# A change to a kernel

A Trainium2 kernel in raw Bass for eight cores. Each change is traced through the code before it is run; then its result is given, and at the end why.

## The inputs

From the reference program:

~~~python
D_MODEL = 1024
BATCH = 1
SEQ = 2048
DEPTH = 1
D_MIX = D_MODEL
D_CONV = D_MIX // 2
CONV_KERNEL = 31
D_GLA_V = D_MIX - D_CONV
D_GLA_K = D_GLA_V // 2
GLA_HEADS = 4
HEAD_K = D_GLA_K // GLA_HEADS
HEAD_V = D_GLA_V // GLA_HEADS
GATE_RANK = 16
GATE_TAU = 16.0
CHUNK = 64
D_FF = ((8 * D_MODEL + 3 * 256 - 1) // (3 * 256)) * 256
D_IN = 2 * D_CONV + 2 * D_GLA_K + 2 * D_GLA_V + GATE_RANK
EPS = 1e-6
kernel_name = "hybrid_conv_gla_adaln_block"
_drawn_inputs = setup_inputs
def setup_inputs(seed: int = 0) -> dict:
    key = jax.random.key(seed)
    ks = jax.random.split(key, 20)
    f32 = jnp.float32
    def nrm(k, shape, scale):
        return jax.random.normal(k, shape, f32) * scale
    return {
        "x": nrm(ks[0], (BATCH, SEQ, D_MODEL), 1.0),
        "c": nrm(ks[1], (BATCH, D_MODEL), 1.0),
        "w_ada": nrm(ks[2], (DEPTH, D_MODEL, 6 * D_MODEL), D_MODEL ** -0.5),
        "b_ada": nrm(ks[3], (DEPTH, 6 * D_MODEL), 0.02),
        "g_mix": 1.0 + nrm(ks[4], (DEPTH, D_MODEL), 0.02),
        "w_in": nrm(ks[5], (DEPTH, D_MODEL, D_IN), D_MODEL ** -0.5),
        "conv_w": nrm(ks[6], (DEPTH, CONV_KERNEL, D_CONV), CONV_KERNEL ** -0.5),
        "conv_b": nrm(ks[7], (DEPTH, D_CONV), 0.02),
        "ln_g": 1.0 + nrm(ks[8], (DEPTH, D_CONV), 0.02),
        "ln_b": nrm(ks[9], (DEPTH, D_CONV), 0.02),
        "w_a2": nrm(ks[10], (DEPTH, GATE_RANK, D_GLA_K), GATE_RANK ** -0.5),
        "b_a2": nrm(ks[11], (DEPTH, D_GLA_K), 0.02),
        "gla_norm_g": 1.0 + nrm(ks[12], (DEPTH, HEAD_V), 0.02),
        "w_out": nrm(ks[13], (DEPTH, D_MIX, D_MODEL), D_MIX ** -0.5),
        "g_ffn": 1.0 + nrm(ks[14], (DEPTH, D_MODEL), 0.02),
        "w_ffn_in": nrm(ks[15], (DEPTH, D_MODEL, 2 * D_FF), D_MODEL ** -0.5),
        "w_ffn_out": nrm(ks[16], (DEPTH, D_FF, D_MODEL), D_FF ** -0.5),
        "w_ada_final": nrm(ks[17], (D_MODEL, 2 * D_MODEL), D_MODEL ** -0.5),
        "b_ada_final": nrm(ks[18], (2 * D_MODEL,), 0.02),
        "g_final": 1.0 + nrm(ks[19], (D_MODEL,), 0.02),
    }
def setup_inputs(seed=0):
    import zlib
    import numpy as np
    out = dict(_drawn_inputs(seed))
    spreads = {}
    factors = {'g_mix': 4.868,
     'conv_b': 48.919,
     'ln_g': 64.0,
     'ln_b': 64.0,
     'b_a2': 8.0,
     'gla_norm_g': 8.0,
     'g_ffn': 15.584,
     'g_final': 9.499,
     'b_ada_final': 3.147}
    for name, (base, spread) in spreads.items():
        noise = np.random.default_rng([zlib.crc32(name.encode()), seed]).standard_normal(out[name].shape)
        drawn = base * np.exp(spread * noise) if base else spread * noise
        out[name] = __import__('jax').numpy.asarray(drawn.astype(out[name].dtype))
    for name, factor in factors.items():
        out[name] = (out[name] * factor).astype(out[name].dtype)
    return out
~~~

## The kernel

This version passes the check below. Parts that the changes do not touch are left out, as marked.

~~~python
from contextlib import ExitStack
import numpy as np
import concourse.bass as bass
from concourse import mybir
ALU = mybir.AluOpType
ACT = mybir.ActivationFunctionType
F32 = mybir.dt.float32
F32R = mybir.dt.float32r
U8 = mybir.dt.uint8
CORES = 8
P = 128
EPS = 1e-6
GATE_TAU = 16.0
C = 128
LEVELS = [64, 32, 16, 8, 4, 2, 1]
T, D = 2048, 1024
OWN = T // CORES
NCH = OWN // C
TAPS, DC = 31, 512
HALO = TAPS - 1
TH = HALO + OWN
KD = D // P
CT = DC // P
RANK, DK = 16, 256
KT = DK // P
HV, DV = 512, 128
HEADS = HV // DV
HEAD_K = DK // HEADS
DF = 2816
FT = DF // P
PT = (T - OWN) // P
KA = RANK + DK
A = KT * NCH
W = 1024
RAW = 5
SPLIT = 6
AHEAD = 3
NM = 512
SLOTS0 = 5
L = range(len(LEVELS))
CV, CG, Q = 0, DC, 2 * DC
K, V = Q + DK, Q + 2 * DK
OG = V + HV
AL = OG + HV
FIRST = (["a", "k0", "k1", "q0", "q1"] + [f"{s}{j}" for j in range(CT) for s in ("cg", "cv")]
         + [f"v{i}" for i in range(4)])
EARLIER = [n for i in range(PT + 1) for n in [f"xt{i}"] * (i < PT) + [f"xn{i - 1}"] * (i > 0)]
GATES = [f"og{j}" for j in range(CT)]
WOUT = [f"wo{k}" for k in range(KD)]
FFN = [f"{s}{f}" for f in range(FT) for s in ("ga", "up", "dn")]
STREAM = FIRST + EARLIER + GATES + WOUT + FFN
LAG = 2
USED = list(FIRST)
for _i in range(PT + LAG):
    USED += [f"xt{_i}" if _i < PT else f"og{_i - PT}"] + [f"xn{_i - LAG}"] * (_i >= LAG)
USED += GATES[LAG:] + WOUT
for _f in range(FT + 1):
# ... lines 58 to 64 stand in the diff
GT1_LATE = 1
BESIDE_TILE = {2: [("sc2", 6)], 3: [("sc2", 7)]} | {i: [("gt1", i - 4)] for i in range(4, 4 + KD - GT1_LATE)}
BESIDE_OUT = [("gt1", k) for k in range(KD - GT1_LATE, KD)]
BESIDE_FFN = {m * 6 + j: [(LATE[3 + m], 2 * j), (LATE[3 + m], 2 * j + 1)] for m in range(3) for j in range(KD // 2)}
FREED = ([(n + AHEAD + RAW, s) for n in sorted(BESIDE_OWN) for s in BESIDE_OWN[n]]
         + [(PLACE[f"xn{i}"] + RAW, s) for i in sorted(BESIDE_TILE) for s in BESIDE_TILE[i]]
         + [(PLACE["ga0"], s) for s in BESIDE_OUT]
         + [(PLACE[f"dn{f}"] + 3 + RAW, s) for f in sorted(BESIDE_FFN) for s in BESIDE_FFN[f]])
SUMS = [s for _, s in FREED]
WV_AFTER = ["xn3", "xn5", "xn7", "xn9"]
WV_PART = KD // len(WV_AFTER)
VECS = [("c", KD), ("sh1", KD), ("sc1", KD), ("sh2", KD), ("sc2", KD), ("g_mix", KD), ("g_ffn", KD), ("conv_b", CT),
        ("ln_g", CT), ("ln_b", CT), ("gla_g", 1), ("taps", TAPS * CT)]
COL, NCOL = {}, 0
for _name, _n in VECS:
    COL[_name] = NCOL
    NCOL += _n
class Line:
    def __init__(self, sem, names):
        self.sem, self.names, self.next = sem, list(names), 0
        self.at = {n: i + 1 for i, n in enumerate(self.names)}
    def done(self, instruction, name):
        assert self.names[self.next] == name, (self.names[self.next], name)
        self.next = (self.next + 1) % len(self.names)
        instruction.then_inc(self.sem, 1)
    def wait(self, engine, name, unit=0):
        value = unit * len(self.names) + self.at[name]
        if value > 0:
            engine.wait_ge(self.sem, value)
def build_program():
    nc = bass.Bass("TRN2", target_bir_lowering=False)
    def dram(name, shape, dtype=F32, kind="ExternalInput"):
        return nc.dram_tensor(name, shape, dtype, kind=kind).ap()
    d_vecs = dram("vecs", [P, NCOL])
    d_eye = dram("eye", [P, P])
    d_later = dram("later", [2, P, P])
    d_valid = dram("valid", [P, PT])
    d_a2 = dram("a2", [RANK + 1, DK])
    d_masks = dram("masks", [P, len(LEVELS) * (C // 2)])
    d_xo = dram("xo", [P, KD, TH])
    d_xown = dram("xown", [NCH, P, D])
    d_wka = dram("wka", [P, KD, KA])
    d_wv = dram("wv", [P, KD, HV])
    d_ada = dram("ada", [8, KD, P, D])
    d_rows = dram("rows", [5, P, D])
    d_win = dram("win", [len(FIRST) + len(GATES), P, W])
    d_xt = dram("xt", [PT, P, W])
    d_xn = dram("xn", [PT, P, W])
    d_wout = dram("wout", [KD, P, W])
    d_wfi = dram("wfi", [2 * FT, P, W])
    d_wfo = dram("wfo", [FT, P, W])
    d_out = dram("y", [OWN, D], kind="ExternalOutput")
    def source(name):
        s, i = name.rstrip("0123456789"), int(name.lstrip("abcdefghijklmnopqrstuvwxyz") or 0)
        if name in FIRST:
            return d_win[FIRST.index(name)]
        return {"og": lambda: d_win[len(FIRST) + i], "xt": lambda: d_xt[i], "xn": lambda: d_xn[i],
                "wo": lambda: d_wout[i], "ga": lambda: d_wfi[i], "up": lambda: d_wfi[FT + i],
                "dn": lambda: d_wfo[i]}[s]()
    with ExitStack() as ctx:
        def sem(name):
            return ctx.enter_context(nc.semaphore(name))
        base = (nc.sbuf_base + 63) // 64 * 64
        room = (nc.sbuf_usable_end - base - 64) // 4 * 4
        ctx.enter_context(nc.sbuf_tensor("arena", [P, room // 4], F32))
        class Region:
            end = 0
            def __init__(self, size):
                self.base = self.next = Region.end
                Region.end += (size + 63) // 64 * 64
                self.limit = Region.end
            def restart(self, at=0):
                self.next = self.base + at
                return self
            def put(self, name, shape, dtype=F32):
                size = int(np.prod(shape)) * (1 if dtype == U8 else 4)
                t = nc.alloc_sbuf_tensor_at(name, [P, *shape], dtype, offset=base + self.next)
                self.next += (size + 31) // 32 * 32
                assert self.next <= self.limit, (name, self.next, self.limit)
                return t
# ... lines 145 to 276 left out
        split_hi, split_lo_v, split_lo_p, used = (sem(n) for n in ("split_hi", "split_lo_v", "split_lo_p", "used"))
# ... lines 278 to 292 left out
        PROJ = [n for n in FIRST if n[0] != "v"] + [f"vn{n}" for n in range(NCH)]
# ... lines 294 to 296 left out
        og_a = Line(sem("og_a"), GATES)
# ... lines 298 to 352 left out
        def split(engine, name):
            if name in BY_POOL:
                engine.wait_ge(split_lo_p, [n for n in STREAM if n in BY_POOL].index(name) + 1)
            else:
                engine.wait_ge(split_lo_v, [n for n in STREAM if n not in BY_POOL].index(name) + 1)
        def through(engine, name):
            engine.wait_ge(used, RELEASED[name])
        def accumulated(engine, line, quarter, last):
            if quarter == QUARTERS[-1]:
                through(engine, last)
            else:
                line.wait(engine, quarter)
        def products(engine, name):
            through(engine, "v3" if name[:2] == "vn" else name)
        block = ctx.enter_context(nc.Block())
        @block.sync
        def _(sp):
            def stream(name):
                n = PLACE[name]
                if n >= RAW:
                    split(sp, STREAM[n - RAW])
                sp.dma_start(raw[:, n % RAW], source(name)).then_inc(loaded[n % RAW], 16)
            def matrices(s):
                m, k = SUMS[s]
                if s >= 2:
                    before = SUMS[s - 2]
                    ada_v.wait(sp, f"{before[0]}{before[1]}")
                sp.dma_start(ada[:, s % 2], d_ada[2 + LATE.index(m), k]).then_inc(ada_in[s % 2], 16)
            sp.dma_start(vecs[:], d_vecs).then_inc(vecs_in, 16)
            sp.dma_start(xo[:], d_xo).then_inc(xo_in, 16)
            for m, name in enumerate(M01):
                for k in range(KD):
                    n = m * KD + k
                    if n >= SLOTS0:
                        before = f"{M01[(n - SLOTS0) // KD]}{(n - SLOTS0) % KD}"
                        m0_v.wait(sp, before)
                    sp.dma_start(ada0[:, n % SLOTS0], d_ada[m, k]).then_inc(ada0_in[n % SLOTS0], 16)
            for n in range(2):
                stream(STREAM[n])
            for to, of in ((eye[:], d_eye), (later[:], d_later[0]), (upto[:], d_later[1]), (valid[:], d_valid),
                           (a2[0:RANK + 1, :], d_a2)):
                sp.dma_start(to, of).then_inc(const_in, 16)
            stream(STREAM[2])
            xn_p.wait(sp, "ss3")
            sp.dma_start(mask_in[:], d_masks).then_inc(masks_in, 16)
            for n in range(3, RAW):
                stream(STREAM[n])
            sp.dma_start(wka[:], d_wka).then_inc(wka_in, 16)
            for s in range(2):
                matrices(s)
            following = 2
            for n in range(RAW, len(STREAM)):
                stream(STREAM[n])
                if STREAM[n] in WV_AFTER:
                    gl_p.wait(sp, f"lev{L[-1]}")
                    part = WV_AFTER.index(STREAM[n])
                    k = slice(part * WV_PART, (part + 1) * WV_PART)
                    sp.dma_start(wv[:, k], d_wv[:, k]).then_inc(wv_in, 16)
                while following < len(SUMS) and FREED[following - 2][0] <= n:
                    matrices(following)
                    following += 1
            assert following == len(SUMS)
            for name, n, columns in (("0", 0, slice(0, D)), ("10", 1, half(0)), ("11", 1, half(1))):
                out_v.wait(sp, name)
                sp.dma_start(d_out[chunk(n), columns], e_out[:, n, columns]).then_inc(out_done, 16)
            sp.wait_ge(out_done, 16 * 3)
        @block.gpsimd
        def _(pool):
            def second_part(name):
                if name not in BY_POOL:
                    return
                n = PLACE[name]
                pool.wait_ge(split_hi, n + 1)
                pool.tensor_tensor(lo[:, n % SPLIT], raw[:, n % RAW], hi[:, n % SPLIT].bitcast(F32),
                                   ALU.subtract).then_inc(split_lo_p, 1)
            zero_p.done(pool.memset(qd[:], 0.0), "qd")
            xn_a.wait(pool, "rstd")
            for k in range(KD):
                xr_p.done(pool.tensor_tensor(xo[:, k], xo[:, k], xrs[:], ALU.mult), f"xr{k}")
            xn_p.wait(pool, "ss3")
            zero_p.done(pool.memset(st[:], 0.0), "st")
# ... lines 434 to 440 stand in the diff
                    zero_p.done(pool.memset(ql[:], 0.0), "ql")
            set_v.wait(pool, "ksum")
            for i in range(PT + LAG):
                if 1 <= i <= PT:
                    j = i - 1
                    pool.wait_ge(e_gh, i)
                    if j == 0:
                        gl_v.wait(pool, f"pick{L[-1]}")
# ... lines 449 to 456 stand in the diff
                    qd_p.done(pool.tensor_tensor(qd[:], qd[:], g_ecum[:].rearrange("p (a o t) -> p a o t", a=A, o=1)
                                                 .to_broadcast([P, A, 2, C]), ALU.mult), "qd")
                if 2 <= i:
                    j = i - 2
                    pool.wait_ge(ev_k, j + 1)
# ... lines 462 to 469 stand in the diff
                second_part(name)
# ... lines 471 to 478 stand in the diff
                x2_p.done(pool.tensor_tensor(e_out[:, n, half(h)], x1[:, n, half(h)], rows[:, 1, half(h)], ALU.mult), f"g{n}{h}")
        @block.scalar
        def _(act):
            def first_part(name):
                n = PLACE[name]
                act.wait_ge(loaded[n % RAW], 16 * (n // RAW + 1))
                if n >= SPLIT:
                    through(act, STREAM[n - SPLIT])
                act.activation(hi[:, n % SPLIT], raw[:, n % RAW], ACT.Copy).then_inc(split_hi, 1)
            def earlier_rstd(i, part):
                n = PLACE[f"xn{i}"]
                if part == 0:
                    act.wait_ge(loaded[n % RAW], 16 * (n // RAW + 1))
                    if i < 2:
                        through(act, STREAM[n - 1 - SPLIT])
                    elif i == 2:
                        gl_p.wait(act, f"lev{L[-1]}")
                    squares = hi[:, (n - 1) % SPLIT] if i < 2 else e_sqo[:]
                    e_sq.done(act.activation(squares, raw[:, n % RAW], ACT.Square, accum_out=e_ssq[:, i:i + 1]), "sq")
                else:
                    e_sq.wait(act, "sq", i)
                    e_sq.done(act.activation(e_rstd[:, i:i + 1], e_ssq[:, i:i + 1], ACT.Ln, scale=1.0 / D, bias=eps[:]), "ln")
                    e_sq.wait(act, "ln", i)
                    e_sq.done(act.activation(e_rstd[:, i:i + 1], e_rstd[:, i:i + 1], ACT.Exp, scale=-0.5), "rstd")
            def own_first_part(k):
                gain_v.wait(act, f"sh1-{k // 2}")
                h_a.wait(act, f"gain{k}")
                h_a.done(act.activation(h_hi[:, k], xo[:, k], ACT.Identity, bias=mods["m_sh1"][:, k:k + 1]), f"hi{k}")
            act.wait_ge(vecs_in, 16)
            set_a.done(act.activation(cact[:], vecs[:, COL["c"]:COL["c"] + KD], ACT.Silu), "cact")
            set_v.wait(act, "eps")
            act.wait_ge(xo_in, 16)
            for q in range(4):
                if q:
                    xn_p.wait(act, f"ss{q - 1}")
                xn_a.done(act.activation(xsq[:], xo[:, 2 * q:2 * q + 2], ACT.Square), f"sq{q}")
            xn_p.wait(act, "ss3")
            xn_a.done(act.activation(xrs[:], bank[7][:, 0:TH], ACT.Ln, scale=1.0 / D, bias=eps[:]), "ln")
            xn_a.wait(act, "ln")
            xn_a.done(act.activation(xrs[:], xrs[:], ACT.Exp, scale=-0.5), "rstd")
            gain_v.wait(act, "gain1")
            for k in range(KD):
                xr_p.wait(act, f"xr{k}")
                h_a.done(act.activation(xo[:, k], xo[:, k], ACT.Copy, scale=mods["gain1"][:, k:k + 1]), f"gain{k}")
            first_part(STREAM[0])
            for k in range(2):
                own_first_part(k)
            first_part(STREAM[1])
            act.wait_ge(const_in, 16 * CONSTS)
            set_v.wait(act, "ones")
            for name, to, of in (("later", later_r, later), ("upto", upto_r, upto)):
                set_a.done(act.activation(to[:], of[:], ACT.Copy), name)
            for k in range(2, KD):
                own_first_part(k)
                if k == 5:
                    first_part(STREAM[2])
            def fold(k0, k1):
                for k in range(k0, k1):
                    gain_v.wait(act, "gain1")
                    act.wait_ge(wka_in, 16)
                    wk_a.done(act.activation(wk_hi[:, k], wka[:, k], ACT.Copy, scale=mods["gain1"][:, k:k + 1]), f"hi{k}")
            def own_gate():
                gl_p.wait(act, "z")
                gl_a.done(act.activation(g_tmp[:], bank[4][:], ACT.Abs), "abs")
                gl_a.wait(act, "abs")
                gl_a.done(act.activation(g_tmp[:], g_tmp[:], ACT.Exp, scale=-1.0), "exp")
                gl_a.wait(act, "exp")
                gl_a.done(act.activation(g_tmp[:], g_tmp[:], ACT.Ln, bias=ones[:, 0:1]), "ln")
            def own_queries():
                proj_a.wait(act, "q1")
                zero_p.wait(act, "qd")
                for e in range(2):
                    r = slice(e * HEAD_K, (e + 1) * HEAD_K)
                    gl_a.done(act.activation(qd[r, :, e], g_q[r, :].rearrange("p (a t) -> p a t", t=C), ACT.Copy), f"qb{e}")
            def own_decays():
                gl_v.wait(act, f"cum{A - 1}")
                gl_v.wait(act, "la")
                gl_a.done(act.activation(g_ecum[:], g_cum[:], ACT.Exp), "ecum")
                for a in range(A):
                    c = slice(a * C, (a + 1) * C)
# ... lines 559 to 593 left out
            for n, name in enumerate(FIRST):
                if STREAM[n + AHEAD] in FIRST + ["xt0"]:
                    first_part(STREAM[n + AHEAD])
# ... lines 597 to 631 left out
            for i in range(PT + LAG):
# ... lines 633 to 638 left out
                for name in {PT - 1: [f"xn{i}"], PT: [], PT + 1: ["og3"]}.get(i, [f"xt{i + 1}"]):
# ... lines 640 to 662 left out
                if i < PT - 1:
                    first_part(f"xn{i}")
                if 1 <= i <= PT:
                    act.wait_ge(ev_k, j + 1)
                    if j >= 2:
                        through(act, f"xn{j - 2}")
# ... lines 669 to 690 left out
            through(act, f"xt{PT - 1}")
# ... lines 692 to 721 left out
            first_part("ga0")
            first_part("up0")
# ... lines 724 to 727 left out
            first_part("dn0")
# ... lines 729 to 731 left out
            for f in range(FT):
                for s in ("ga", "up"):
                    if f + 1 < FT:
# ... lines 735 to 739 left out
                if f + 1 < FT:
                    first_part(f"dn{f + 1}")
# ... lines 742 to 752 left out
                if f >= 2:
                    through(act, f"dn{f - 2}")
# ... lines 755 to 758 left out
        def _(dve):
            def second_part(name):
                if name in BY_POOL:
                    return
                n = PLACE[name]
                dve.wait_ge(split_hi, n + 1)
                dve.tensor_tensor(lo[:, n % SPLIT], raw[:, n % RAW], hi[:, n % SPLIT].bitcast(F32),
                                  ALU.subtract).then_inc(split_lo_v, 1)
# ... lines 767 to 799 left out
            second_part(STREAM[0])
# ... lines 801 to 914 left out
            for n, name in enumerate(FIRST):
                if STREAM[n + AHEAD] in FIRST + ["xt0"]:
                    second_part(STREAM[n + AHEAD])
                if name in BY_V:
                    conv_input(name)
                for m, k in BESIDE_OWN.get(n, []):
                    vector_step(m, k)
                if n in beside:
                    beside[n]()
                if 5 <= n < 5 + len(LEVELS) + 1:
                    mask(n - 5)
            set_v.done(dve.memset(e_at[0:RANK + 1, :], 1.0), "eaT")
            set_v.done(dve.memset(e_ksum[:], 0.0), "ksum")
            def conv_norm(step):
                if step == -1:
                    dve.wait_ge(ep_r, PT)
                    for j in range(CT):
                        conv_v.wait(dve, f"{j}t{TAPS - 1}")
                    for to, of, name in ((csq[0], (conv[:, 0], conv[:, 1]), "c01"), (csq[1], (conv[:, 2], conv[:, 3]), "c23"),
                                         (crs[:], (csq[0], csq[1]), "sum")):
                        if name == "sum":
                            ln_v.wait(dve, "c23")
                        ln_v.done(dve.tensor_tensor(to, *of, ALU.add), name)
                elif step == 0:
                    ln_p.wait(dve, "mean")
                    for j in range(CT):
                        ln_v.done(dve.scalar_tensor_tensor(conv[:, j], bank[3][:, 0:OWN], -1.0 / DC, conv[:, j],
                                                           ALU.mult, ALU.add), f"d{j}")
                    for to, of, name in ((csq[0], csq[1], "q01"), (csq[2], csq[3], "q23"), (csq[0], csq[2], "squares")):
                        ln_a.wait(dve, f"q{CT - 1}")
                        if name == "squares":
                            ln_v.wait(dve, "q23")
                        ln_v.done(dve.tensor_tensor(to, to, of, ALU.add), name)
                elif step == 1:
                    ln_a.wait(dve, "rstd")
                    for j in range(CT):
                        ln_v.wait(dve, f"d{j}")
                        ln_v.done(dve.tensor_tensor(conv[:, j], conv[:, j], crs[:], ALU.mult), f"n{j}")
                else:
                    for j in range(CT):
                        ln_a.wait(dve, f"hi{j}")
                        ln_v.done(dve.tensor_tensor(yc_lo[:, j], conv[:, j], yc_hi[:, j].bitcast(F32), ALU.subtract), f"lo{j}")
            def row_sum(to, name, h, b):
                dve.wait_ge(row_in[{"gt1": 0, "gt2": 1, "scf": 2, "shf": 3}[name]], 16)
                sum_p.wait(dve, f"{name}-{h}")
                row_v.done(dve.tensor_tensor(to[:, half(h)], b[:], to[:, half(h)], ALU.add), f"{name}-{h}")
            def convolve(first, count):
                for n in range(first, min(first + count, TAPS * CT)):
                    k, j = divmod(n, CT)
                    tap = vec("taps", k * CT + j)
                    if k == 0:
                        proj_v.wait(dve, f"cv{j}")
                        ins = dve.tensor_scalar(conv[:, j], u[:, j, 0:OWN], tap, vec("conv_b", j), ALU.mult, ALU.add)
                    else:
                        conv_v.wait(dve, f"{j}t{k - 1}")
                        ins = dve.scalar_tensor_tensor(conv[:, j], u[:, j, k:k + OWN], tap, conv[:, j], ALU.mult, ALU.add)
                    conv_v.done(ins, f"{j}t{k}")
            def second_gain():
                sum_p.wait(dve, "sc2")
                gain_v.done(dve.tensor_tensor(mods["m_sc2"][:], bank[3][:, 0:KD], vecs[:, COL["sc2"]:COL["sc2"] + KD], ALU.add), "sc2")
                gain_v.wait(dve, "sc2")
                gain_v.done(dve.scalar_tensor_tensor(mods["gain2"][:], mods["m_sc2"][:], 1.0,
                                                     vecs[:, COL["g_ffn"]:COL["g_ffn"] + KD], ALU.add, ALU.mult), "gain2")
            def earlier_gate(i):
                gate = e_la[:, i % 2]
                if i >= 2:
                    dve.wait_ge(ep_gl, i - 1)
                e_g.wait(dve, "abs", i)
                ev_g.done(dve.tensor_scalar(gate, bank[i % 2][:, 0:DK], 0.0, 1.0 / GATE_TAU, ALU.min, ALU.mult), "min")
                some_convolution(0)
                e_g.wait(dve, "ln", i)
                ev_g.wait(dve, "min", i)
                ev_g.done(dve.scalar_tensor_tensor(gate, e_tmp[:], -1.0 / GATE_TAU, gate, ALU.mult, ALU.add), "la")
            def some_convolution(place):
                convolve(some_convolution.done, CONV_STEPS[place])
                some_convolution.done += CONV_STEPS[place]
            some_convolution.done = 0
            for i in range(PT + LAG):
                j = i - 1
                if 2 <= i <= PT:
# ... lines 995 to 1000 stand in the diff
                    if i >= 2:
                        dve.wait_ge(ev_k, i - 1)
                        dve.wait_ge(ep_t, i - 1)
                    if i == 0:
                        gain_v.wait(dve, "cb")
                    dve.scalar_tensor_tensor(e_ka[:, i % 2], bank[i % 2][:, 0:KA], e_rstd[:, i:i + 1], cb[:],
                                             ALU.mult, ALU.add).then_inc(ev_ka, 1)
                if i == 0:
# ... lines 1009 to 1014 stand in the diff
                    some_convolution(2)
                if 1 <= i <= PT:
                    dve.wait_ge(e_e, j + 1)
# ... lines 1018 to 1023 stand in the diff
                    some_convolution(3)
                if 1 <= i <= PT:
                    dve.wait_ge(e_h, j + 1)
                    dve.wait_ge(ev_k, j + 1)
                    if j >= 2:
                        through(dve, f"xn{j - 2}")
                    dve.scalar_tensor_tensor(e_lo[:, j % 2], e_dec[:, j % 2], e_rstd[:, j:j + 1], e_hi[:, j % 2].bitcast(F32),
                                             ALU.mult, ALU.subtract).then_inc(ev_lo, 1)
                if i == PT - 2:
                    second_gain()
            convolve(some_convolution.done, TAPS * CT)
            conv_norm(-1)
            through(dve, f"xn{PT - 1}")
            for k in range(KD):
                s_a.wait(dve, f"t{k}")
                s_v.done(dve.scalar_tensor_tensor(mt[:, k], m_bank[k], mods["gain1"][:, k:k + 1], mt[:, k], ALU.mult, ALU.add), f"mt{k}")
            conv_norm(0)
            second_part("wo0")
            s_p.wait(dve, "kv")
            s_a.wait(dve, "s")
            for f in range(KT):
                ins = dve.scalar_tensor_tensor(state1[:, f], state0[:, f], g_ecum[:, (f * NCH + 1) * C - 1:(f * NCH + 1) * C],
                                               bank[2][:, (KT + f) * DV:(KT + f + 1) * DV], ALU.mult, ALU.add)
            s_v.done(ins, "s1")
            conv_norm(1)
            second_part("wo2")
            conv_norm(2)
            second_part("wo4")
            for m, k in BESIDE_OUT:
                vector_step(m, k)
            for n in range(NCH):
                if n == 1:
                    second_part("wo6")
                s_a.wait(dve, f"rstd{n}")
                s_v.done(dve.tensor_scalar(rs[:, n], rs[:, n], vec("gla_g"), HEAD_K ** -0.5, ALU.mult, ALU.mult), f"g{n}")
                og_a.wait(dve, f"og{CT - 1}")
                s_v.wait(dve, f"g{n}")
                s_v.done(dve.tensor_tensor(rs[:, n].rearrange("p (h t) -> p h t", h=HEADS),
                                           rs[:, n].rearrange("p (h t) -> p h t", h=HEADS), sog[:, :, chunk(n)], ALU.mult), f"sog{n}")
                s_v.wait(dve, f"sog{n}")
                s_v.done(dve.tensor_tensor(oy[:, n], bank[0 if n == 0 else 3][:], rs[:, n], ALU.mult), f"y{n}")
                s_a.wait(dve, f"hi{n}")
                s_v.done(dve.tensor_tensor(yg_lo[:, :, chunk(n)], oy[:, n].rearrange("p (h t) -> p h t", h=HEADS),
                                           yg_hi[:, :, chunk(n)].bitcast(F32), ALU.subtract), f"lo{n}")
                row_sum(gt1, "gt1", n, bank[1])
            second_part("ga0")
            second_part("up0")
            def residual(line, gains, n, h, step):
                if step == 0:
                    line.done(dve.tensor_tensor(gated[:, 2 * n + h], out_bank[n][h][:], gains[:, half(h)], ALU.mult), f"m{n}{h}")
                else:
                    line.wait(dve, f"m{n}{h}")
                    line.done(dve.tensor_tensor(x1[:, n, half(h)], x1[:, n, half(h)], gated[:, 2 * n + h], ALU.add), f"x{n}{h}")
            dve.wait_ge(xown_in, 16)
            row_v.wait(dve, "gt1-1")
            s_p.wait(dve, "s")
            for n, h in QUARTER:
                accumulated(dve, wo_p, f"{n}{h}", WOUT[-1])
                for step in range(2):
                    residual(x1_v, gt1, n, h, step)
            gain_v.wait(dve, "gain2")
            gain_v.wait(dve, "sh2")
            def ffn_input(k):
                x1_p.wait(dve, f"t{NCH - 1}{k // 2}")
                if k >= 4:
                    h2_a.wait(dve, f"hi{k - 4}")
                    if k % 2:
                        h2_p.wait(dve, f"lo{k - 4}")
                    else:
# ... lines 1093 to 1098 stand in the diff
                if k % 2 == 0:
                    h2_a.wait(dve, f"hi{k}")
                    h2_v.done(dve.tensor_tensor(h2_lo[:, k], h2t[:, k % 4], h2_hi[:, k].bitcast(F32), ALU.subtract), f"lo{k}")
                if k + 2 < KD:
                    ffn_input(k + 2)
            for f in range(FT):
                if f - 1 - ROW_AFTER in ROW_STEPS:
                    i, h = divmod(ROW_STEPS.index(f - 1 - ROW_AFTER), 2)
                    row_sum(rows[:, i], LATE[3 + i], h, bank[3])
                for s in ("ga", "up"):
                    if f + 1 < FT:
                        second_part(f"{s}{f + 1}")
                ff_a.wait(dve, "silu", f)
                if f >= 2:
                    ff_a.wait(dve, "hi", f - 2)
                    ff_v.wait(dve, "lo", f - 2)
                ff_v.done(dve.tensor_tensor(af[:, f % 2], bank[f % 3][:, OWN:2 * OWN], sil[:, f % 2], ALU.mult), "a")
                if f + 1 < FT:
                    second_part(f"dn{f + 1}")
                ff_a.wait(dve, "hi", f)
                ff_v.done(dve.tensor_tensor(act_lo[:, f % 2], af[:, f % 2], act_hi[:, f % 2].bitcast(F32), ALU.subtract), "lo")
                for m, k in BESIDE_FFN.get(f, []):
                    vector_step(m, k)
                if f in ROW_STEPS[::2]:
                    m = LATE[3 + ROW_STEPS.index(f) // 2]
                    row_a.wait(dve, m)
                    if m != "gt2":
                        sum_p.wait(dve, f"{LATE[LATE.index(m) - 1]}-1")
                    row_v.done(dve.tensor_tensor(p_lo[:], pacc[:], p_hi[:].bitcast(F32), ALU.subtract), f"{m}-lo")
                if f == ROW_STEPS[-1] + ROW_AFTER + 2:
                    row_v.wait(dve, "scf-1")
                    dve.wait_ge(row_in[4], 16)
                    row_v.done(dve.scalar_tensor_tensor(rows[:, 1], rows[:, 1], 1.0, rows[:, 3], ALU.add, ALU.mult), "gf")
            row_v.wait(dve, "gf")
            def finish(n, columns, name):
                x2_a.wait(dve, f"rstd{n}")
                out_v.done(dve.scalar_tensor_tensor(e_out[:, n, columns], e_out[:, n, columns], n_rstd[:, NCH + n:NCH + n + 1],
                                                    rows[:, 2, columns], ALU.mult, ALU.add), name)
            x1_v.wait(dve, f"x{QUARTERS[-1]}")
            for n in range(NCH):
                for step in range(2):
                    for h in range(2):
                        if step == 0:
                            accumulated(dve, dn_p, f"{n}{h}", f"dn{FT - 1}")
                        residual(x2_v, rows[:, 0], n, h, step)
            x2_v.wait(dve, f"x{n}{h}")
            x2_v.done(dve.tensor_tensor(e_out[:, n, half(h)], x1[:, n, half(h)], rows[:, 1, half(h)], ALU.mult), f"g{n}{h}")
            x2_p.wait(dve, "g01")
            finish(0, slice(0, D), "0")
            x2_p.wait(dve, "g10")
            finish(1, half(0), "10")
            x2_v.wait(dve, "g11")
            finish(1, half(1), "11")
        @block.tensor
        def _(pe):
            def made(name):
                split(pe, name)
                return PLACE[name] % SPLIT
            def free(ins, name):
                free.count += 1
                assert RELEASED[name] == free.count, name
                ins.then_inc(used, 1)
            free.count = 0
            def three(out, terms, start=True, stop=True):
                for n, (w1, w2, r1, r2) in enumerate(terms):
                    pe.matmul(out, w1, r1, start=start and n == 0, stop=False)
                    pe.matmul(out, w1, r2, start=False, stop=False)
                    ins = pe.matmul(out, w2, r1, start=False, stop=stop and n == len(terms) - 1)
                return ins
            set_v.wait(pe, "ones")
            for q in range(4):
                xn_a.wait(pe, f"sq{q}")
                for k in range(2):
                    ins = pe.matmul(bank[7][:, 0:TH], ones[:], xsq[:, k], start=(q == k == 0), stop=(q == 3 and k == 1))
                xn_p.done(ins, f"ss{q}")
            def column_sum(out, acc, line, name):
                for j in range(KD):
                    ins = pe.matmul(out[:, j:j + 1], acc[:, j * P:(j + 1) * P], ones[:, 0:1], start=True, stop=True)
                line.done(ins, name)
            m0_v.wait(pe, f"sc1{KD - 1}")
# ... lines 1179 to 1252 left out
            for n, name in enumerate(FIRST):
# ... lines 1254 to 1268 left out
            def earlier_project(i):
                s = made(f"xt{i}")
# ... lines 1271 to 1281 left out
                free(ins, f"xt{i}")
# ... lines 1283 to 1304 left out
            def earlier_update(i, part):
                s = made(f"xn{i}")
# ... lines 1307 to 1356 left out
            for i in range(1, PT + LAG):
# ... lines 1358 to 1371 left out
                if i >= LAG:
                    free(earlier_update(i - LAG, 1), f"xn{i - LAG}")
# ... lines 1374 to 1466 left out
            def narrow(f, n, h):
                s = made(f"dn{f}")
                ff_v.wait(pe, "lo", f)
                return three(out_bank[n][h][:], [(act_hi[:, f % 2, chunk(n)], act_lo[:, f % 2, chunk(n)],
                                                  hi[:, s, half(h)], lo[:, s, half(h)])], start=f == 0, stop=f == FT - 1)
            for f in range(FT):
                if f >= 3:
                    ff_v.wait(pe, "a", f - 3)
                if f == 0:
                    widen(f, ["ga0", "up0"])
                else:
# ... lines 1478 to 1481 left out
                    free(ins, f"dn{f - 1}")
# ... lines 1483 to 1485 left out
            for n, h in QUARTER:
                ins = narrow(FT - 1, n, h)
                if (n, h) == QUARTER[-1]:
                    free(ins, f"dn{FT - 1}")
# ... lines 1490 to 1499 left out
def kernel(x, c, w_ada, b_ada, g_mix, w_in, conv_w, conv_b, ln_g, ln_b, w_a2, b_a2, gla_norm_g, w_out, g_ffn,
# ... lines 1501 to 1512 left out
    for name in FIRST + GATES:
# ... lines 1514 to 1518 left out
    blocks = [wv[:, 2 * int(n[1]):2 * int(n[1]) + 2].reshape(P, W) if n[0] == "v" else tile(heads[n]).reshape(P, W)
              for n in FIRST + GATES]
# ... lines 1521 to 1523 left out
    shared = {
# ... lines 1525 to 1536 left out
        "wfi": wfi.reshape(KD, P, 2 * FT, P).transpose(2, 1, 0, 3).reshape(2 * FT, P, W),
        "wfo": np.asarray(w_ffn_out[0]).reshape(FT, P, W),
    }
    shared = {n: np.ascontiguousarray(a) for n, a in shared.items()}
    before = np.concatenate([np.zeros((T - OWN, D), x.dtype), x], axis=0)
    maps = []
    for core in range(CORES):
# ... lines 1544 to 1546 left out
        maps.append({**shared,
# ... lines 1548 to 1550 left out
                     "xn": np.ascontiguousarray(earlier),
                     "xt": np.ascontiguousarray(earlier.reshape(PT, P, KD, P).transpose(0, 3, 2, 1).reshape(PT, P, W))})
# ... lines 1553 to 1555 left out
~~~

## The check

Each version is built for the chip and then run in the instruction-level simulator with its race detector on. The run must end, and the outputs must be finite and agree with the reference within bounds. A version can fail by a data race, a semaphore race, a deadlock, NaN or inf, wrong values, a read of memory that it has not written, or a refusal by the build. The simulator fills memory that was never written with NaN and refuses most reads of bytes that still belong to an earlier tile. The race detector takes semaphore waits and drains, with what follows from them, as order. Queue order serves between TensorE's matmuls and transposes, except in the row-tile case below; on another engine it does not order a compute instruction's write after an earlier compute instruction's read, whatever the distance. It also counts as data races, when nothing orders them, two engines on one PSUM bank and 32-partition quadrant, reads included; two matmuls from different row tiles of one tiling mode into one bank and quadrant; and two Pool instructions in which different Q7 cores both read or both write the same 16 partitions, the cores being counted from each operand's start partition. A wait on an engine's compute instruction covers its earlier compute instructions. Most reads of SBUF or PSUM bytes last written under another tensor's name are refused, padding included.

## Change 1, to the kernel above

~~~diff
--- before.py
+++ after.py
@@ -58,7 +58,7 @@
     USED += ([f"ga{_f}", f"up{_f}"] if _f < FT else []) + ([f"dn{_f - 1}"] if _f else [])
 PLACE = {name: n for n, name in enumerate(STREAM)}
 RELEASED = {name: n + 1 for n, name in enumerate(USED)}
-BY_POOL = set(FIRST[1:] + EARLIER + GATES[2:] + WOUT[1::2] + ["ga0", "up0"] + [n for n in FFN if n[:2] == "dn"])
+BY_POOL = set(FIRST[1:] + GATES[2:] + WOUT[1::2] + ["ga0", "up0"])
 LATE = ["sh2", "sc2", "gt1", "gt2", "scf", "shf"]
 BESIDE_OWN = ({0: [("sh2", 0), ("sh2", 1)], 7: [("sh2", 7)]} | {n: [("sh2", n + 1)] for n in range(1, 6)}
               | {n: [("sc2", n - 11)] for n in range(11, 17)})
@@ -434,7 +434,7 @@
             for n in range(AHEAD):
                 second_part(STREAM[n])
             for n, name in enumerate(FIRST):
-                if STREAM[n + AHEAD] in FIRST + ["xt0"]:
+                if STREAM[n + AHEAD] in FIRST:
                     second_part(STREAM[n + AHEAD])
                 if n == 3:
                     m0_p.wait(pool, f"sh1-{KD // 2 - 1}")
@@ -449,8 +449,6 @@
                     if j >= 2:
                         pool.wait_ge(ep_r, j)
                     pool.tensor_tensor(la_lo[:, j % 2], e_la[:, j % 2], la_hi[:, j % 2].bitcast(F32), ALU.subtract).then_inc(ep_gl, 1)
-                if i + 1 < PT:
-                    second_part(f"xt{i + 1}")
                 if i == 1:
                     gl_p.wait(pool, "diag1")
                     gl_a.wait(pool, "ecum")
@@ -462,8 +460,6 @@
                     if j:
                         pool.wait_ge(es_p, j)
                     pool.tensor_tensor(e_ksum[:], e_ksum[:], e_dec[:, j % 2], ALU.add).then_inc(es_p, 1)
-                if i < PT:
-                    second_part(f"xn{i}")
                 if i >= PT - 1:
                     second_part(f"og{i - PT + 1}")
             for name in GATES[CT - 1:] + WOUT + FFN[:2]:
@@ -471,8 +467,6 @@
             for k in range(1, KD, 2):
                 h2_a.wait(pool, f"hi{k}")
                 h2_p.done(pool.tensor_tensor(h2_lo[:, k], h2t[:, k % 4], h2_hi[:, k].bitcast(F32), ALU.subtract), f"lo{k}")
-            for f in range(FT):
-                second_part(f"dn{f}")
             row_v.wait(pool, "gf")
             for n, h in QUARTER[:-1]:
                 x2_v.wait(pool, f"x{n}{h}")
@@ -995,6 +989,8 @@
                     earlier_gate(j)
                 if i > 1:
                     some_convolution(1)
+                if i + 1 < PT:
+                    second_part(f"xt{i + 1}")
                 if i < PT:
                     e_sq.wait(dve, "rstd", i)
                     through(dve, f"xt{i}")
@@ -1009,6 +1005,8 @@
                     own_picks(0, len(LEVELS))
                     earlier_gate(0)
                     own_diagonal()
+                if i == PT - 1:
+                    second_part(f"xn{i}")
                 if i in (PT - 1, PT):
                     second_part(f"og{i - PT + 1}")
                 else:
@@ -1018,6 +1016,8 @@
                     dve.wait_ge(ev_ka, j + 1)
                     dve.scalar_tensor_tensor(e_dec[:, j % 2], e_ka[:, j % 2, RANK:KA], valid[:, j:j + 1], e_dec[:, j % 2],
                                              ALU.mult, ALU.mult).then_inc(ev_k, 1)
+                if i < PT - 1:
+                    second_part(f"xn{i}")
                 for m, k in BESIDE_TILE.get(i, []):
                     vector_step(m, k)
                 if i in CONV_TILES:
@@ -1093,6 +1093,7 @@
                         h2_v.wait(dve, f"lo{k - 4}")
                 h2_v.done(dve.tensor_scalar(h2t[:, k % 4], bank[1 + k // 2][:, k % 2 * OWN:(k % 2 + 1) * OWN],
                                             mods["gain2"][:, k:k + 1], mods["m_sh2"][:, k:k + 1], ALU.mult, ALU.add), f"t{k}")
+            second_part("dn0")
             ffn_input(0)
             ffn_input(1)
             for k in range(KD):
~~~

### Trace

1. The diff, hunk by hunk.
 - `BY_POOL` loses `EARLIER` (every xt and xn) and every dn. This alters which counter, `split_lo_p` or `split_lo_v`, `split` waits on.
 - Pool's FIRST loop no longer offers xt0.
 - Pool's tile loop drops xt{i+1} and xn{i}.
 - Pool's tail drops the dn loop.
 - DVE gains xt{i+1} ahead of `e_sq.wait(dve, "rstd", i)`, xn13 ahead of og0 at i=13, xn{i} after the `ev_k` instruction for i<13, and dn0 ahead of `ffn_input(0)`.
 - Buffers: `raw` (5 slots), `hi` and `lo` (6 slots). No new names, banks or sizes.

2. Does DVE issue its parts in STREAM order, as the index wait on `split_lo_v` demands? PT = 1792/128 = 14 and FIRST has 17 names. Places are xt0=17, xt1=18, xn0=19, xt2=20, and so on to xt13=42, xn12=43, xn13=44. DVE takes xt0 in its FIRST loop at n=14, whose condition already includes it. Trip 0 gives xt1, xn0; trip 6 gives xt7, xn6; trip 12 gives xt13, xn12. Trip 13 gives xn13, og0, and trip 14 gives og1. Then come wo0, wo2, wo4, wo6, dn0, and ga{f+1}, up{f+1}, dn{f+1} through dn21. The existing `second_part(f"dn{f + 1}")` becomes live. Each name appears once, in order.

3. Pool's counter now covers FIRST[1:], og2, og3, wo1, wo3, wo5, wo7, ga0, up0: 24 parts. Pool takes og2 at i=15, then `GATES[CT - 1:] + WOUT + FFN[:2]`. The order agrees.

4. Can xt{i+1} on DVE wait on something DVE does later? It waits for `split_hi` 19+2i. ACT's part waits through STREAM[12+2i], which is xt{i-2} for i≥3. Its load waits for the split of STREAM[13+2i], xn{i-3}, produced three trips earlier. For trip 0, STREAM[12] is cv3, count 13, while the passing DVE already waits for xt0, count 18, before `own_picks`. The printed ACT loop takes xt{i+1} near its head; its previous trip ends with `ev_k` i-1, signalled by DVE trip i-1. Lines 633 to 638 are not printed.

5. Does xn{i} close a cycle? ACT issues it before `act.wait_ge(ev_k, j + 1)`, and DVE reaches it after signalling that `ev_k`. ACT's slot needs xn{i-3}, which PE releases in its trip i-1; that needs `e_lo` for tile i-3, issued by DVE in trip i-2. At i=13 ACT's table puts xn13 at the head of the trip, which is why DVE takes it before og0 there.

6. Are the slots guarded with DVE writing? `lo[n%6]` is written after `split_hi`, whose ACT instruction waited for PE's release of n-6. `hi[n%6]` is refilled only after PE used n, and PE waited for the subtract. SP refills `raw[n%5]` after the split; xn's square reading raw is ahead of first_part on ACT, so `split_hi` covers it.

7. Did Pool's removed parts order anything else? The candidate is e_ksum's read of `e_dec[:, j % 2]`, refilled at tile j+2. Pool issues `la_lo` for tile j+2 in trip j+3, after that read in trip j+2, and signals `ep_gl`. DVE's reuse of `e_la` waits on `ep_gl` explicitly. The decay's consumers of `ep_gl` lie in unprinted PE lines, but the data path la_lo, cumulative sum, decay orders the refill without a split.

8. Vector sums: xn{i} now precedes `vector_step` in trip i. Tile 4's gt1 0 is fetched once SP reaches n=28, which needs the split of xn2 and tile 2's step. Both are earlier. At n=67 SP needs dn1, issued in f=0, then f=0's steps, which follow with their data already asked for by n=57.

9. FFN middle trip: DVE issues "a" for f, then dn{f+1}, then waits for hi f. ACT takes dn{f+1} before the unprinted lines 742 to 752. Its slot needs dn{f-1}, which needs only "lo" f-1 and earlier splits.

10. dn0 is the delicate one: DVE waits for `split_hi` 60 before producing any h2 tile. If ACT converted h2 before `first_part("dn0")`, the two would stop. Lines 724 to 727 lie before dn0 and 729 to 731 after it; neither is printed, so the position of h2_hi is not settled. Printed prerequisites close: dn0's slot needs wo4 and its load needs the split of wo5, neither needing h2.

11. Legality: DVE `tensor_tensor` on SBUF float operands is what it already runs for wo0. Two SBUF inputs in different quadrants could, together with a later Vector instruction, be the hang that the Trainium skill's VectorE page describes; all three operands start at partition 0.

12. Forecast: order, counts and slots agree. The riskiest access is dn0's early wait; the printed `through` and load conditions close, with the unprinted h2 position as the remaining risk. A pass is expected, and deadlock is the alternative.

Verdict before the run: it passes the check (chance of passing: 80 in 100).

### Result

The version passed the check. It also gave the right result on a Trainium2 chip.

## Why change 1 passed

A near version failed with a data race:

~~~text
RaceCondition: Single-core race (core 0)
READ(raw_63) without proper synchronization with prior op WRITE(raw_63) that updates loaded4 to 160, but this READ only waited on loaded4 >= 144. The prior op is SDMA packets on HWDGE queue of SP (qSPDynamicHW) engines 0,1,2,3,4,5,6,7,8,9,10,11,12,13,14,15 (#103 on engine 0).
Prior Instruction I-332 :  SP DMACopy out=[dt.float32@raw_63_set+4096:[[5120, 128], [1, 1024]]] in=[dt.float32@wout_set:[[1024, 128], [1, 1024]]] queue=qSPDynamicHW mode=Copy oob_is_err=True cce_op=AluOpType.bypass single_packet=False ant_dge_precooked=True  update:S[loaded4]+=16
[cut]
~~~

From that version to this one:

~~~diff
--- before.py
+++ after.py
@@ -1006,4 +1006,6 @@
                     earlier_gate(0)
                     own_diagonal()
+                if i == PT - 1:
+                    second_part(f"xn{i}")
                 if i in (PT - 1, PT):
                     second_part(f"og{i - PT + 1}")
@@ -1015,5 +1017,5 @@
                     dve.scalar_tensor_tensor(e_dec[:, j % 2], e_ka[:, j % 2, RANK:KA], valid[:, j:j + 1], e_dec[:, j % 2],
                                              ALU.mult, ALU.mult).then_inc(ev_k, 1)
-                if i < PT:
+                if i < PT - 1:
                     second_part(f"xn{i}")
                 for m, k in BESIDE_TILE.get(i, []):
~~~

DVE counts its finished parts on `split_lo_v`. For a name outside `BY_POOL`, `split` waits for its index among the STREAM names outside `BY_POOL`, plus one, so DVE must issue its parts in STREAM order. The weak place is trip 13, where xn13 (n=44) must precede og0 (n=45). With "a" first and 28 xt/xn parts after it, xn13 is count 29 and og0 count 30. The added `if i == PT - 1: second_part(f"xn{i}")` stands before the og0 line and keeps that order.

The near version kept `if i < PT` after the `ev_k` instruction, so at i=13 og0's increment arrived as the 29th. SP's wait `split(sp, STREAM[n - RAW])` for n=49 asks for xn13 and was met by it. SP then loaded wo0 into slot 49 % 5 = 4, which xn13 still held.

The message fits: the write from `wout_set` at offset 4096 (slot 4) raises loaded4 to 160 = 16·(49//5+1). The read had waited for 144 = 16·(44//5+1), xn13's load. The message's read is cut off; likely it is DVE's subtract for xn13. The deciding rule comes from the code: a counter shared by many names, waited for at each name's place in the list, proves each name done only if the increments follow the list order.

The trace in hindsight. The forecast was right. Step 2 decided it: it lists xn13 before og0 against the index wait.

Step 5 is false in "which is why DVE takes it before og0 there". ACT's table is not the reason: `split_hi` would hold DVE in either order. The reason is that og0's increment would be taken for xn13's, count 29. Step 12 accordingly names dn0 as riskiest and misses this place. Step 5's "ACT's slot needs xn{i-3}" holds only for i from 3 to 12: xn13 is at n=44, so its slot needs STREAM[38], xt11, which USED releases before xn10.

Steps 4, 6, 7, 9 and 10 rest partly on left-out lines: ACT's trip head, the square's position, PE's `ep_gl` and `dn` lines, and h2's position. The pass settles the deadlock doubts of steps 4, 5, 9 and 10 and step 7's ordering doubt.

To carry over. When work that signals a shared counter moves to another engine, list that engine's issue order at every loop end and compare it with the order from which the waits compute their counts.
